# A change to a kernel

A Trainium2 kernel in Tile. Each change is traced through the code before it is run; then its result is given, and at the end why.

## The inputs

From the reference program:

~~~python
D_MODEL = 2048
BATCH = 1
SEQ = 256
DEPTH = 1
CHUNK = 64
HEAD_DIM = 128
D_MIX = D_MODEL
W_A = 6 * HEAD_DIM
W_B = 6 * HEAD_DIM
N_POOL_GROUPS = 4
POOL_WINDOWS = (2, 4, 8, 16)
G_C = HEAD_DIM
W_C = N_POOL_GROUPS * G_C
D_IN_TOT = 3 * W_A + 2 * W_B + W_C
K_SHORT = 3
K_CONFORMER = 31
K_FFN = 3
D_FF = 5632
RMS_EPS = 1e-6
LN_EPS = 1e-5
kernel_name = "hybrid_conv_pool_streaming_trunk"
_drawn_inputs = setup_inputs
def setup_inputs(seed: int = 0) -> dict:
    key = jax.random.key(seed)
    ks = jax.random.split(key, 20)
    f32 = jnp.float32
    nrm = lambda k, shape, scale: jax.random.normal(k, shape, f32) * scale
    gain = lambda k, shape: 1.0 + 0.05 * jax.random.normal(k, shape, f32)
    return {
        "x": jax.random.normal(ks[0], (BATCH, SEQ, D_MODEL), f32),
        "norm_mix_pre": gain(ks[1], (DEPTH, D_MODEL)),
        "norm_mix_post": gain(ks[2], (DEPTH, D_MODEL)),
        "norm_ffn_pre": gain(ks[3], (DEPTH, D_MODEL)),
        "norm_ffn_post": gain(ks[4], (DEPTH, D_MODEL)),
        "w_in": nrm(ks[5], (DEPTH, D_MODEL, D_IN_TOT), D_MODEL ** -0.5),
        "conv_a_w": nrm(ks[6], (DEPTH, K_SHORT, W_A), K_SHORT ** -0.5),
        "conv_b_w": nrm(ks[7], (DEPTH, K_CONFORMER, W_B), K_CONFORMER ** -0.5),
        "conv_b_bias": nrm(ks[8], (DEPTH, W_B), 0.01),
        "ln_b_gain": gain(ks[9], (DEPTH, W_B)),
        "ln_b_bias": nrm(ks[10], (DEPTH, W_B), 0.01),
        "pool_w": nrm(ks[11], (DEPTH, N_POOL_GROUPS, G_C, G_C), G_C ** -0.5),
        "pool_scale": 1.0 + 0.1 * jax.random.normal(ks[12], (DEPTH, W_C), f32),
        "w_out": nrm(ks[13], (DEPTH, D_MIX, D_MODEL), D_MIX ** -0.5),
        "w_up": nrm(ks[14], (DEPTH, D_MODEL, 2 * D_FF), D_MODEL ** -0.5),
        "conv_ffn_w": nrm(ks[15], (DEPTH, K_FFN, 2 * D_FF), K_FFN ** -0.5),
        "conv_ffn_bias": nrm(ks[16], (DEPTH, 2 * D_FF), 0.01),
        "w_down": nrm(ks[17], (DEPTH, D_FF, D_MODEL), D_FF ** -0.5),
    }
def setup_inputs(seed=0):
    import zlib
    import numpy as np
    out = dict(_drawn_inputs(seed))
    spreads = {}
    factors = {'conv_b_bias': 6.861, 'ln_b_gain': 2.693, 'ln_b_bias': 22.232, 'conv_ffn_bias': 6.916}
    for name, (base, spread) in spreads.items():
        noise = np.random.default_rng([zlib.crc32(name.encode()), seed]).standard_normal(out[name].shape)
        drawn = base * np.exp(spread * noise) if base else spread * noise
        out[name] = __import__('jax').numpy.asarray(drawn.astype(out[name].dtype))
    for name, factor in factors.items():
        out[name] = (out[name] * factor).astype(out[name].dtype)
    return out
~~~

## The kernel

This version passes the check below. Parts that the changes do not touch are left out, as marked.

~~~python
from contextlib import ExitStack
import concourse.bass as bass
import concourse.tile as tile
from concourse import mybir
from concourse.masks import make_identity
from concourse._compat import with_exitstack
F32 = mybir.dt.float32
F32R = mybir.dt.float32r
BF16 = mybir.dt.bfloat16
AF = mybir.ActivationFunctionType
ALU = mybir.AluOpType
P = 128
T = 256
D = 2048
KD = D // P
N_HEADS = 6
N_POOL = 4
K_B = 31
KF = 44
RMS_EPS = 1e-6
LN_EPS = 1e-5
WINDOWS = (2, 4, 8, 16)
_FIELDS = [
    ("g_mix", KD), ("g_post", KD), ("g_ffn", KD), ("ca", 3 * N_HEADS), ("cb", K_B * N_HEADS),
    ("cbb", N_HEADS), ("lng", N_HEADS), ("lnb", N_HEADS), ("ps", N_POOL), ("cf", 3 * 2 * KF),
    ("cfb", 2 * KF),
]
_AT, _n = {}, 0
for _name, _w in _FIELDS:
    _AT[_name] = _n
    _n += _w
NV = _n
GROUP_IN, GROUP_OUT, GROUP_UP = 4, 8, 8
IN_PAIRS = (
    [("head", i, (18 + i, 24 + i)) for i in range(N_HEADS)]
    + [("pool", g, (30 + g, 31 + g)) for g in range(0, N_POOL, 2)]
    + [
        x
        for i in range(0, N_HEADS, 2)
        for x in (
            ("cv", i, (6 + i, 12 + i)),
            ("cv", i + 1, (7 + i, 13 + i)),
            ("b", i, (i, i + 1)),
        )
    ]
)
IN_ORDER = [m for _, _, pair in IN_PAIRS for m in pair]
OUT_ORDER = [12, 13, 14, 15] + list(range(0, 12))
UP_ORDER = [x for j in range(KF) for x in (j, KF + j)]
# ... lines 50 to 57 stand in the diff
    const = ctx.enter_context(tc.tile_pool(name="const", bufs=1))
    units = ctx.enter_context(tc.tile_pool(name="units", bufs=5))
    psum = ctx.enter_context(tc.tile_pool(name="psum", bufs=3, space=bass.MemoryType.PSUM))
    psmall = ctx.enter_context(tc.tile_pool(name="psmall", bufs=2, space=bass.MemoryType.PSUM))
    stat = ctx.enter_context(tc.tile_pool(name="stat", bufs=2))
    stream = (
        [w_in[i] for i in range(68)]
        + [w_out[i] for i in range(32)]
        + [w_up[i] for i in range(176)]
# ... lines 67 to 76 stand in the diff
    def load(i, pieces=1):
# ... lines 78 to 95 stand in the diff
    done = [0]
    def ahead(i, fn=None):
        todo = range(done[0], min(i + AHEAD + 1, len(stream)))
        done[0] = max(done[0], todo.stop)
        for j in todo:
            split_hi(j)
            if fn:
                fn()
                fn = None
# ... lines 105 to 153 stand in the diff
    keep_busy(10)
# ... lines 155 to 177 stand in the diff
        return ps[:, :2]
    def token_rsqrt(parts_, count, eps, name):
        return rsqrt(squares_by_token(parts_, name), 2, count, eps, name)
# ... lines 181 to 187 stand in the diff
        return ps[:, :T]
# ... lines 189 to 208 stand in the diff
                c = slice(kk * P, (kk + 1) * P)
                args = (whi[:, c], wlo[:, c], ht[:, order[k]], k == 0, k == KD - 1)
                if wide:
# ... lines 212 to 223 stand in the diff
        pss = []
        for m in range(n // 4):
            ps = banks(f"{name}{m}")
            pss += [ps[:, j].rearrange("p (j t) -> p j t", j=2) for j in range(2)]
        rows = 8 // n
# ... lines 229 to 235 stand in the diff
                for m in range(n):
                    c = slice((kk * n + m) * P, (kk * n + m + 1) * P)
                    product(
# ... lines 239 to 245 stand in the diff
        return t[:, :, : 2 * T].rearrange("p k (j t) -> p k j t", j=2)
    def twice(t):
# ... lines 248 to 253 stand in the diff
            if not first:
# ... lines 255 to 261 stand in the diff
            pin(nc.scalar.activation(ht[:, k, 0], xT[:, k], AF.Copy, scale=v(gain, k)))
        def make_lo(k, ht, gain):
            pin(nc.vector.scalar_tensor_tensor(
# ... lines 265 to 287 stand in the diff
        loading[0] = False
        y_t = padded(mix, "y_t")
# ... lines 290 to 379 stand in the diff
            def spread():
# ... lines 381 to 449 stand in the diff
                if i == N_HEADS - 1:
                    layer_norm()
            elif kind == "pool":
                for j in range(2):
                    pool_group(i + j, ps[:, j])
            elif kind == "cv":
# ... lines 456 to 501 stand in the diff
            stats["m_y"] = m
        for m in range(GROUP_OUT, KD - 2, 2):
            out_tiles(m, mm_pair(u0, f"o{m}", y_t, OUT_ORDER))
# ... lines 505 to 516 stand in the diff
        pin(nc.vector.scalar_tensor_tensor(
# ... lines 518 to 524 stand in the diff
        ahead(u0)
        pin(nc.scalar.activation(yo[:, KD - 1], last, AF.Copy, scale=v("g_post", KD - 1)))
        h2 = padded(const, "h2", tag="ht")
        sum_2 = const.tile([P, T], F32, name="sum_2")
        def scale_y(kg, ks=None):
            ks = ks or slice(2 * kg, 2 * kg + 2)
            r = r_y[:, None, :].to_broadcast([P, ks.stop - ks.start, T])
            pin(nc.vector.tensor_tensor(yo[:, ks], yo[:, ks], r, ALU.mult))
        def add_x(kg, ks=None):
            ks = ks or slice(2 * kg, 2 * kg + 2)
            pin(nc.vector.tensor_tensor(xT[:, ks], xT[:, ks], yo[:, ks], ALU.add))
            for k in range(ks.start, ks.stop):
                make_hi(k, h2, "g_ffn")
        def parts_of(kg):
            for k in (2 * kg, 2 * kg + 1):
                make_lo(k, h2, "g_ffn")
        def weave(k):
            ahead(u0 + k, lambda: elementwise(k))
        def elementwise(k):
            kg, odd = divmod(k, 2)
            if k == 0:
                for j in range(2):
                    scale_y(0, slice(j, j + 1))
                    add_x(0, slice(j, j + 1))
                    make_lo(j, h2, "g_ffn")
            if not odd:
                if kg < 7:
                    scale_y(kg + 1)
                    add_x(kg + 1)
            else:
                if kg < 7:
                    parts_of(kg + 1)
                sq = mixt.tile([P, 2, T], F32, tag="sq", name=f"sq2{kg}")
                pin(nc.scalar.activation(sq, xT[:, 2 * kg : 2 * kg + 2], AF.Square))
# ... lines 559 to 565 stand in the diff
    with tc.tile_pool(name="ffn", bufs=1) as ffn, tc.tile_pool(name="ffnt", bufs=2) as ffnt:
        g_hi = ffn.tile([P, KF, T], F32R, name="g_hi")
        g_lo = ffn.tile([P, KF, T], F32R, name="g_lo")
        r2_bc = ffn.tile([P, T], F32, name="r2_bc")
        def scales():
            r_2 = token_rsqrt([sum_2], D, RMS_EPS, "x2")
            later(1, lambda: nc.scalar.activation(r2_bc, over_partitions(r_2, "x2"), AF.Copy))
            for i, n in enumerate((1, 2, 4, 6)):
                later(n, lambda i=i: gate(i, first[i]))
        later(1, scales)
        blocks = {}
        def transpose_blocks(c):
            t = units.tile([P, 4, T], F32, tag="raw", bufs=4, name=f"blocks{c}")
            blocks[c] = t
            tc.keep_in_program_order(nc.vector.transpose(
                t.rearrange("p k t -> p (k t)"),
                xT[:, 4 * c : 4 * c + 4].rearrange("p k t -> p (k t)"),
            ))
        def move_blocks(c, a):
            for b in range(4):
                src = blocks[c].rearrange("p k (h t) -> p (k h) t", h=2)
                dst = xT[:, 4 * c : 4 * c + 4].rearrange("p k (h t) -> p (k h) t", h=2)
                nc.sync.dma_start(
                    dst[32 * b : 32 * b + 32, :, 32 * a : 32 * a + 32],
                    src[32 * a : 32 * a + 32, :, 32 * b : 32 * b + 32],
                )
        def conv3(u, m, name):
            cf = lambda k: v("cf", k * 2 * KF + m)
            a = ffnt.tile([P, T], F32, tag=name, name=f"{name}{m}")
            nc.scalar.activation(a, u, AF.Identity, scale=cf(2), bias=v("cfb", m))
            for s in (1, 2):
                nc.vector.scalar_tensor_tensor(
                    a[:, s:], u[:, : T - s], cf(2 - s), a[:, s:], ALU.mult, ALU.add
                )
            return a
        def gate(j, ps):
            u = ffnt.tile([P, 2, T], F32, tag="u", name=f"u{j}")
            if ps.shape[-1] == T:
                nc.vector.tensor_tensor(u, ps, twice(r2_bc), ALU.mult)
            else:
                nc.scalar.activation(u, ps[:, :, T:], AF.Copy)
                nc.vector.tensor_tensor(u, ps[:, :, :T], u, ALU.add)
                nc.vector.tensor_tensor(u, u, twice(r2_bc), ALU.mult)
            a = conv3(u[:, 0], j, "cg")
            nc.scalar.activation(a, a, AF.Silu)
            b = conv3(u[:, 1], KF + j, "cv")
            nc.gpsimd.tensor_tensor(a, a, b, ALU.mult)
            nc.scalar.activation(g_hi[:, j], a, AF.Copy)
            nc.vector.tensor_tensor(g_lo[:, j], a, g_hi[:, j].bitcast(F32), ALU.subtract)
        n_first = GROUP_UP // 2
        for j in range(n_first, KF):
            ps = mm_pair(u0, f"gv{j}", h2, wide=True)
            u0 += 4
            if j == n_first:
                later(4, lambda ps=ps: gate(n_first, ps))
            elif j == n_first + 1:
                later(1, lambda ps=ps: gate(n_first + 1, ps))
            else:
                gate(j, ps)
            if 4 <= j < 28:
                c, at = divmod(j - 4, 6)
                if at == 0:
                    transpose_blocks(c)
                elif at < 5:
                    move_blocks(c, at - 1)
        tail_sb = const.tile([P, 4, D], F32, tag="ht", name="tail_sb")
        yg = [tail_sb[:, h] for h in range(2)]
        g_post, junk = tail_sb[:, 2], tail_sb[:, 3]
        nc.scalar.dma_start(g_post, g_row.to_broadcast([P, D]))
        ssq = [stat.tile([P, 4], F32, name=f"ssq{h}", tag=f"ssq{h}") for h in range(2)]
        def mm_rows(u, kg, pss, halves=(0, 1)):
            ahead(u)
            whi, wlo = parts[u]
            for j in range(2):
                k = 2 * kg + j
                w1, w2 = whi[:, j * 512 : (j + 1) * 512], wlo[:, j * 512 : (j + 1) * 512]
                for h in halves:
                    s = slice(h * P, (h + 1) * P)
                    nc.tensor.matmul(pss[h], g_hi[:, k, s], w1, start=(k == 0), stop=False)
                    nc.tensor.matmul(pss[h], g_hi[:, k, s], w2, start=False, stop=False)
                    nc.tensor.matmul(pss[h], g_lo[:, k, s], w1, start=False, stop=(k == KF - 1))
        def square_block(nb, h, ps):
            c = slice(nb * 512, (nb + 1) * 512)
            nc.scalar.activation(
                junk[:, c], ps, AF.Square, accum_out=ssq[h][:, nb : nb + 1]
            )
        def gain_block(nb, h, ps):
            c = slice(nb * 512, (nb + 1) * 512)
            nc.vector.tensor_tensor(yg[h][:, c], ps, g_post[:, c], ALU.mult)
        n_kg = KF // 2
        tail = 4
        for nb in range(4):
            pair = banks(f"d{nb}")
            ps = [pair[:, h] for h in range(2)]
            for kg in range(n_kg - (tail if nb == 3 else 0)):
                mm_rows(u0 + nb * n_kg + kg, kg, ps)
# ... lines 662 to 666 left out
        for h in range(2):
            s = stat.tile([P, 1], F32, tag="s1", name=f"s{h}")
            nc.vector.tensor_reduce(s, ssq[h][:, :3], mybir.AxisListType.X, ALU.add)
            m = stat.tile([P, 1], F32, tag="m3", name=f"mean3{h}")
            nc.vector.tensor_scalar(m, s, 1.0 / D, RMS_EPS, ALU.mult, ALU.add)
            mean3.append(m)
        def x2(h, k, n):
            return xT[:, k : k + n, h * P : (h + 1) * P]
        def by_tile(t):
            return t.rearrange("p (k c) -> p k c", c=P)
        for h in range(2):
            for kg in range(n_kg - tail, n_kg):
                mm_rows(u0 + 3 * n_kg + kg, kg, ps, (h,))
            square_block(3, h, ps[h])
            m = stat.tile([P, 1], F32, tag="m1", name=f"m_f{h}")
            nc.vector.tensor_scalar(
                m, ssq[h][:, 3:4], 1.0 / D, mean3[h], ALU.mult, ALU.add
            )
            r = stat.tile([P, 1], F32, tag="r1", name=f"r_f{h}")
            nc.gpsimd.tensor_tensor(r, m, mhalf[:, :1], ALU.pow)
            gain_block(3, h, ps[h])
            for k, n in ((0, 4), (4, 4), (8, 4), (12, 4)):
                c = slice(k * P, (k + n) * P)
                y = by_tile(yg[h][:, c])
                if k == 8:
                    nc.scalar.activation(y, y, AF.Copy, scale=r)
                    nc.gpsimd.tensor_tensor(y, y, x2(h, k, n), ALU.add)
                else:
                    nc.vector.scalar_tensor_tensor(y, y, r, x2(h, k, n), ALU.mult, ALU.add)
                nc.sync.dma_start(out[h * P : (h + 1) * P, c], yg[h][:, c])
def _lay_out(np, i):
    f = np.ascontiguousarray
    x = i["x"].reshape(T, D)
    xt = f(x.reshape(T, 4, 4, P).transpose(1, 3, 2, 0).reshape(4, P, 4 * T))
    cols = lambda a, n: a.reshape(-1, n, P).transpose(2, 0, 1).reshape(P, -1)
    vec = f(np.concatenate([
        cols(i["norm_mix_pre"][0], KD), cols(i["norm_mix_post"][0], KD),
        cols(i["norm_ffn_pre"][0], KD), cols(i["conv_a_w"][0], N_HEADS),
        cols(i["conv_b_w"][0], N_HEADS), cols(i["conv_b_bias"][0], N_HEADS),
        cols(i["ln_b_gain"][0], N_HEADS), cols(i["ln_b_bias"][0], N_HEADS),
# ... lines 707 to 709 left out
    def by_columns(w, order, group, rows=None):
        t = w.reshape(KD, P, -1, P)
# ... lines 712 to 714 left out
        head = t[:, :, order[:group]].reshape(KD // n, n, P, group, P).transpose(0, 2, 1, 3, 4)
        tail = t[:, :, order[group:]].reshape(2, 8, P, -1, P).transpose(3, 0, 2, 1, 4)
        return f(np.concatenate([head.reshape(-1, P, 1024), tail.reshape(-1, P, 1024)]))
    w_down = i["w_down"][0].reshape(KF // 2, 2, P, 4, 512).transpose(3, 0, 2, 1, 4)
    return {
        "xt": xt, "vec": vec, "g_row": f(i["norm_ffn_post"]), "pool_w": f(i["pool_w"][0]),
        "w_in": by_columns(i["w_in"][0], IN_ORDER, GROUP_IN),
        "w_out": by_columns(i["w_out"][0], NATURAL[:KD], GROUP_OUT, OUT_ORDER),
# ... lines 723 to 725 left out
def kernel(**inputs):
# ... lines 727 to 732 left out
    for name, a in laid.items():
        arrays[f"in_{name}"] = a
        args.append(nc.dram_tensor(f"in_{name}", a.shape, mybir.dt.from_np(a.dtype), kind="ExternalInput").ap())
    args.append(nc.dram_tensor("out_0", (T, D), F32, kind="ExternalOutput").ap())
# ... lines 737 to 739 left out
    return np.asarray(r.results[0]["out_0"]).reshape(1, T, D)
~~~

## The check

Each version is built for the chip and then run in the instruction-level simulator with its race detector on. The run must end, and the outputs must be finite and agree with the reference within bounds. A version can fail by a data race, a semaphore race, a deadlock, NaN or inf, wrong values, a read of memory that it has not written, or a refusal by the build. The simulator fills memory that was never written with NaN and refuses most reads of bytes that still belong to an earlier tile. Tile gives a tile its slot at its first write; tiles of one tag take their slots in the order in which the code first writes them, while other ready work may be reordered; a deadlock over slots is found when the kernel is built.

## Change 1, to the kernel above

~~~diff
--- before.py
+++ after.py
@@ -50,8 +50,8 @@
 NATURAL = list(range(KF))
 PAD = 8
 AHEAD = 4
-POOL_TAPS = 8
-PACE = {"head": 5, "pool": 4, "cv": 4, "b": 5}
+SLOT, SPLIT, TAP = 11.2, 4.9, 1.65
+LOAD = {"head": 2.8, "pool": 3.2, "cv": 3.2, "b": 2.8}
 @with_exitstack
 def trunk_kernel(ctx: ExitStack, tc, xt, vec, g_row, pool_w, w_in, w_out, w_up, w_down, out):
     nc = tc.nc
@@ -67,10 +67,20 @@
         + [w_down[i] for i in range(88)]
     )
     raws, parts = {}, {}
-    pinned, loading = [False], [True]
+    pinned, loading = [True], [True]
     def pin(ins, where=pinned):
         if where[0]:
             tc.keep_in_program_order(ins)
+        return ins
+    class InOrder:
+        def __init__(self, engine):
+            self.engine = engine
+        def __getattr__(self, name):
+            issue = getattr(self.engine, name)
+            return lambda *a, **kw: pin(issue(*a, **kw))
+    tensor, vector, scalar, gpsimd = (
+        InOrder(e) for e in (nc.tensor, nc.vector, nc.scalar, nc.gpsimd)
+    )
     def cut(pieces):
         n = 1024 // pieces
         return [slice(c * n, (c + 1) * n) for c in range(pieces)]
@@ -78,18 +88,22 @@
         raws[i] = units.tile([P, 1024], F32, tag="raw", bufs=4, name=f"raw{i}")
         for s in cut(pieces):
             pin(nc.sync.dma_start(raws[i][:, s], stream[i][:, s]), loading)
-    def split_hi(i, pieces=1):
+    def split_hi(i, pieces=1, ahead=None):
         if i not in raws:
             load(i)
         hi = units.tile([P, 1024 + PAD], F32R, tag="whi", name=f"whi{i}")[:, :1024]
         lo = units.tile([P, 1024 + PAD], F32R, tag="wlo", name=f"wlo{i}")[:, :1024]
         parts[i] = (hi, lo)
-        for s in cut(pieces):
+        for j, s in enumerate(cut(pieces)):
+            if ahead:
+                ahead(j)
             pin(nc.scalar.activation(hi[:, s], raws[i][:, s], AF.Copy))
-    def split_lo(i, pieces=1):
+    def split_lo(i, pieces=1, ahead=None):
         raw = raws.pop(i)
         hi, lo = parts[i]
-        for s in cut(pieces):
+        for j, s in enumerate(cut(pieces)):
+            if ahead:
+                ahead(j)
             pin(nc.vector.tensor_tensor(
                 lo[:, s], raw[:, s], hi[:, s].bitcast(F32), ALU.subtract
             ))
@@ -105,49 +119,61 @@
             split_lo(j)
         if fn:
             fn()
-    background, late = [], []
-    clock, closed = [0], [False]
-    def run_background(n):
-        while n > 0 and background and not closed[0]:
-            background.pop(0)()
-            n -= 1
-    def later(n, fn):
-        late.append((clock[0] + n, fn))
-    def tick():
+    background, late, waiting = [], [], []
+    clock, closed, credit = [0], [False], [0.0]
+    def work(cost, fn):
+        background.append((cost, fn))
+    def later(n, fn, cost=0):
+        late.append((clock[0] + n, fn, cost))
+    def begin(u):
+        ahead(u)
         clock[0] += 1
+        credit[0] = min(credit[0], 0) + SLOT - SPLIT
         due = [e for e in late if e[0] <= clock[0]]
         for e in due:
             late.remove(e)
+            credit[0] -= e[2]
             e[1]()
+        while waiting:
+            evacuate = waiting.pop(0)
+            credit[0] -= evacuate[0]
+            evacuate[1]()
+        while background and not closed[0] and credit[0] >= background[0][0]:
+            cost, fn = background.pop(0)
+            credit[0] -= cost
+            fn()
     def finish_background():
         while background or late:
-            run_background(len(background))
+            while background and not closed[0]:
+                background.pop(0)[1]()
             if late:
                 late.pop(0)[1]()
     xT = const.tile([P, KD, T], F32, name="xT")
     vec_sb = const.tile([P, NV], F32, name="vec_sb")
     n_first = 3 * KD
-    def load_x(k, n):
+    def load_x(k, n, engine=nc.sync):
         src = xt[k // 4][:, (k % 4) * T : (k % 4 + n) * T]
-        pin(nc.sync.dma_start(xT[:, k : k + n].rearrange("p k t -> p (k t)"), src), loading)
+        pin(engine.dma_start(xT[:, k : k + n].rearrange("p k t -> p (k t)"), src), loading)
     load_x(0, 1)
-    nc.scalar.dma_start(vec_sb[:, :n_first], vec[:, :n_first])
+    scalar.dma_start(vec_sb[:, :n_first], vec[:, :n_first])
+    load_x(1, 1, nc.scalar)
+    load_x(2, 2, nc.scalar)
     load(0, 2)
-    load_x(1, 1)
-    for c in range(1, 4):
+    load(1, 2)
+    for c in range(2, 4):
         load_x(2 * c, 2)
         load(c)
     idle = const.tile([P, P], BF16, name="idle")
-    nc.vector.memset(idle, 0.0)
+    vector.memset(idle, 0.0)
     table = const.tile([P, 1], F32, name="table")
-    nc.scalar.activation(table, idle[:, :1], AF.Copy)
+    scalar.activation(table, idle[:, :1], AF.Copy)
     def banks(name):
         return psum.tile([P, 2, 512], F32, tag="mm", name=name)
     def keep_busy(n):
         warm = banks("warm")[:, 0]
         for _ in range(n):
             tc.keep_in_program_order(
-                nc.tensor.matmul(
+                tensor.matmul(
                     warm, idle, idle[:, None, :].to_broadcast([P, 4, P]), start=True, stop=True
                 )
             )
@@ -155,23 +181,23 @@
     def v(name, i):
         return vec_sb[:, _AT[name] + i : _AT[name] + i + 1]
     ones = const.tile([P, P], F32, name="ones")
-    nc.gpsimd.memset(ones, 1.0)
+    gpsimd.memset(ones, 1.0)
     ident = const.tile([P, P], F32, name="ident")
     make_identity(nc, ident)
     mhalf = const.tile([P, 2], F32, name="mhalf")
-    nc.gpsimd.memset(mhalf, -0.5)
+    gpsimd.memset(mhalf, -0.5)
     def rsqrt(ssq, n, count, eps, name):
         m = stat.tile([P, n], F32, tag=f"m{n}", name=f"m_{name}")
         pin(nc.vector.tensor_scalar(m, ssq, 1.0 / count, eps, ALU.mult, ALU.add))
         r = stat.tile([P, n], F32, tag=f"r{n}", name=f"r_{name}")
-        nc.gpsimd.tensor_tensor(r, m, mhalf[:, :n], ALU.pow)
+        gpsimd.tensor_tensor(r, m, mhalf[:, :n], ALU.pow)
         return r
     def squares_by_token(parts_, name):
         ps = psmall.tile([P, 512], F32, tag="small", name=f"ss_{name}")
         cols = [(t, o) for t in parts_ for o in range(0, t.shape[-1], T)]
         for h in range(2):
             for n, (t, o) in enumerate(cols):
-                nc.tensor.matmul(
+                tensor.matmul(
                     ps[:, h : h + 1], t[:, o + h * P : o + (h + 1) * P], ones[:, :1],
                     start=(n == 0), stop=(n == len(cols) - 1),
                 )
@@ -181,7 +207,7 @@
     def over_partitions(r, name):
         ps = psmall.tile([P, 512], F32, tag="small", name=f"bc_{name}")
         for h in range(2):
-            nc.tensor.matmul(
+            tensor.matmul(
                 ps[:, h * P : (h + 1) * P], r[:, h : h + 1].to_broadcast([P, P]), ident,
                 start=True, stop=True,
             )
@@ -189,20 +215,20 @@
     def product(ps, w_hi, w_lo, h, opens, last):
         terms = ((w_hi, h[:, 0]), (w_hi, h[:, 1]), (w_lo, h[:, 0]))
         for n, (w, x) in enumerate(terms):
-            nc.tensor.matmul(
+            tensor.matmul(
                 ps, w, x, start=opens and n == 0, stop=last and n == 2, skip_group_check=True
             )
     def wide_product(ps, w_hi, w_lo, h, opens, last):
         def by_lo():
-            nc.tensor.matmul(ps[:, :T], w_lo, h[:, 0], start=False, stop=False)
+            tensor.matmul(ps[:, :T], w_lo, h[:, 0], start=False, stop=False)
         if last:
             by_lo()
-        nc.tensor.matmul(ps, w_hi, h, start=opens, stop=last)
+        tensor.matmul(ps, w_hi, h, start=opens, stop=last)
         if not last:
             by_lo()
     def mm_column(u0, ps, ht, order=NATURAL, wide=False):
         for h in range(2):
-            ahead(u0 + h)
+            begin(u0 + h)
             whi, wlo = parts.pop(u0 + h)
             for kk in range(8):
                 k = 8 * h + kk
@@ -212,12 +238,9 @@
                     wide_product(ps, *args)
                 else:
                     product(ps[:, :T], *args)
-            tick()
-    def mm_pair(u0, name, ht, order=NATURAL, between=None, wide=False):
+    def mm_pair(u0, name, ht, order=NATURAL, wide=False):
         ps = banks(name)
         mm_column(u0, ps[:, 0], ht, order, wide)
-        if between:
-            between()
         mm_column(u0 + 2, ps[:, 1], ht, order, wide)
         return ps if wide else ps[:, :, :T]
     def mm_group(u0, name, ht, n, before, order=NATURAL):
@@ -229,7 +252,7 @@
         for u in range(KD // rows):
             for kk in range(rows):
                 before(rows * u + kk)
-            ahead(u0 + u)
+            begin(u0 + u)
             whi, wlo = parts.pop(u0 + u)
             for kk in range(rows):
                 k = rows * u + kk
@@ -239,7 +262,6 @@
                         pss[m // 2][:, m % 2], whi[:, c], wlo[:, c], ht[:, order[k]],
                         k == 0 and m % 2 == 0, k == KD - 1,
                     )
-            tick()
         return pss
     def padded(pool, name, **kw):
         t = pool.tile([P, KD, 2 * T + PAD], F32R, name=name, **kw)
@@ -248,6 +270,7 @@
         return t[:, None, :].to_broadcast([P, 2, T])
     with tc.tile_pool(name="mix", bufs=1) as mix, tc.tile_pool(name="mixt", bufs=2) as mixt:
         h1 = padded(const, "h1", tag="ht")
+        stats = {}
         sum_x = mix.tile([P, 512], F32, tag="sum", name="sum_x")
         def square_sum(src, total, first, name):
             sq = total
@@ -255,7 +278,7 @@
                 sq = mixt.tile([P, 512], F32, tag="sq", name=name)
             pin(nc.scalar.activation(sq, src, AF.Square))
             if not first:
-                nc.gpsimd.tensor_tensor(total, total, sq, ALU.add)
+                gpsimd.tensor_tensor(total, total, sq, ALU.add)
         def two(t, kg):
             return t[:, 2 * kg : 2 * kg + 2].rearrange("p k t -> p (k t)")
         def make_hi(k, ht, gain):
@@ -265,23 +288,36 @@
                 ht[:, k, 1], xT[:, k], v(gain, k), ht[:, k, 0].bitcast(F32),
                 ALU.mult, ALU.subtract,
             ))
+        def step(n):
+            ks = (2 * n, 2 * n + 1)
+            if n:
+                for k in ks:
+                    make_hi(k, h1, "g_mix")
+                split_hi(n, 2 if n < 3 else 1)
+                for k in ks:
+                    make_lo(k, h1, "g_mix")
+                split_lo(n, 2 if n < 3 else 1)
+            else:
+                split_hi(0, 2, ahead=lambda j: make_hi(j, h1, "g_mix"))
+                split_lo(0, 2, ahead=lambda j: make_lo(j, h1, "g_mix"))
+            if 0 < n < 5:
+                load_x(2 * n + 6, 2)
+            square_sum(two(xT, n), sum_x, n == 0, f"sqx{n}")
+            done[0] = n + 1
+        def scales_a():
+            stats["rx"] = token_rsqrt([sum_x], D, RMS_EPS, "x")
         def start(k):
-            make_hi(k, h1, "g_mix")
-            make_lo(k, h1, "g_mix")
-            if k == 0:
-                split_hi(0, 2)
-                split_lo(0, 2)
-                done[0] = 1
-            kg = k // 2
-            if k % 2:
-                if 0 < kg < 5:
-                    load_x(2 * kg + 6, 2)
-                square_sum(two(xT, kg), sum_x, kg == 0, f"sqx{kg}")
+            if k % 2 == 0:
+                for n in range(done[0], min(k // 2 + AHEAD + 1, KD // 2)):
+                    step(n)
+            if k == KD - 4:
+                later(2, scales_a)
+                later(3, lambda: token_scales())
         first = mm_group(0, "in", h1, GROUP_IN, start)
         edge = mix.tile([P, N_POOL, 16], F32, name="edge")
         for g, w in enumerate(WINDOWS):
             for t in range(w - 1):
-                nc.gpsimd.memset(edge[:, g, t : t + 1], float(w) / (t + 1))
+                gpsimd.memset(edge[:, g, t : t + 1], float(w) / (t + 1))
         pin(nc.sync.dma_start(vec_sb[:, n_first:], vec[:, n_first:]), loading)
         pw_sb = mix.tile([P, N_POOL, P], F32, name="pw_sb")
         pin(nc.sync.dma_start(pw_sb, pool_w.rearrange("g c d -> c g d")), loading)
@@ -290,90 +326,73 @@
         yo = mix.tile([P, KD, T], F32, name="yo")
         glu6 = mix.tile([P, N_HEADS, T], F32, name="glu6")
         acc6 = mix.tile([P, N_HEADS, 2, T], F32, name="acc6")
-        accp = mix.tile([P, 2, T], F32, name="accp")
-        stats = {}
+        totals = [mix.tile([P, T], F32, name=f"lnt{j}") for j in range(2)]
         def token_scales():
             bc = over_partitions(stats["rx"], "x")
             r_bc = mix.tile([P, T], F32, name="r_bc")
-            nc.scalar.activation(r_bc, bc, AF.Copy)
+            scalar.activation(r_bc, bc, AF.Copy)
             rr_bc = mix.tile([P, T], F32, name="rr_bc")
-            nc.scalar.activation(rr_bc, bc, AF.Square)
+            scalar.activation(rr_bc, bc, AF.Square)
             stats["r"], stats["rr"] = r_bc, rr_bc
         def keep(k, y):
-            nc.scalar.activation(y_t[:, k, 0], y, AF.Copy)
-            nc.vector.tensor_tensor(y_t[:, k, 1], y, y_t[:, k, 0].bitcast(F32), ALU.subtract)
+            scalar.activation(y_t[:, k, 0], y, AF.Copy)
+            vector.tensor_tensor(y_t[:, k, 1], y, y_t[:, k, 0].bitcast(F32), ALU.subtract)
         def tmp(name):
             return mixt.tile([P, T], F32, tag="t", bufs=7, name=name)
         heads = {}
         def head_glu(i, ps):
             vg = mixt.tile([P, 2, T], F32, tag="vg", name=f"vg{i}")
-            nc.vector.tensor_tensor(vg, ps, twice(stats["r"]), ALU.mult)
-            nc.scalar.activation(vg[:, 1], vg[:, 1], AF.Sigmoid)
+            vector.tensor_tensor(vg, ps, twice(stats["r"]), ALU.mult)
+            scalar.activation(vg[:, 1], vg[:, 1], AF.Sigmoid)
             glu = glu6[:, i]
-            nc.gpsimd.tensor_tensor(glu, vg[:, 0], vg[:, 1], ALU.mult)
+            gpsimd.tensor_tensor(glu, vg[:, 0], vg[:, 1], ALU.mult)
             acc = [acc6[:, i, j] for j in range(2)]
             cb = lambda s: v("cb", (K_B - 1 - s) * N_HEADS + i)
-            nc.scalar.activation(acc[0], glu, AF.Identity, scale=cb(0), bias=v("cbb", i))
-            nc.scalar.activation(acc[1], glu, AF.Copy, scale=cb(1))
+            def open_():
+                scalar.activation(
+                    acc[0], glu, AF.Identity, scale=cb(0), bias=v("cbb", i)
+                )
+                scalar.activation(acc[1], glu, AF.Copy, scale=cb(1))
             def tap(s):
                 a, o = acc[s % 2], s - s % 2
-                nc.vector.scalar_tensor_tensor(
+                vector.scalar_tensor_tensor(
                     a[:, o:], glu[:, : T - o], cb(s), a[:, o:], ALU.mult, ALU.add
                 )
             def close():
-                nc.gpsimd.tensor_tensor(
+                gpsimd.tensor_tensor(
                     acc[0][:, 1:], acc[0][:, 1:], acc[1][:, : T - 1], ALU.add
                 )
-            ap = accp[:, i % 2]
-            base = K_B - POOL_TAPS
-            def pool_tap(s):
-                if s == base:
-                    nc.scalar.activation(ap, glu, AF.Copy, scale=cb(s))
-                    return
-                o = s - base
-                p = tmp(f"p{i}_{s}")
-                nc.scalar.activation(p[:, : T - o], glu[:, : T - o], AF.Copy, scale=cb(s))
-                nc.gpsimd.tensor_tensor(ap[:, o:], ap[:, o:], p[:, : T - o], ALU.add)
-            def pool_close():
-                nc.gpsimd.tensor_tensor(
-                    acc[1][:, base - 1 :], acc[1][:, base - 1 :], ap[:, : T - base + 1], ALU.add
-                )
-            def both(s):
-                tap(s)
-                if s - 2 < POOL_TAPS:
-                    pool_tap(base + s - 2)
-                if s - 2 == POOL_TAPS:
-                    pool_close()
-            for s in range(2, base):
-                background.append(lambda s=s: both(s))
-            background.append(close)
+                if i:
+                    a = heads[0][0] if i == 1 else totals[0]
+                    gpsimd.tensor_tensor(totals[0], a, acc[0], ALU.add)
             heads[i] = acc
+            later(2, open_)
+            for s in range(2, K_B):
+                work(TAP, lambda s=s: tap(s))
+            work(0, close)
         def layer_norm():
             acc = [heads[i][0] for i in range(N_HEADS)]
             sq = [heads[i][1] for i in range(N_HEADS)]
-            tot = [mix.tile([P, T], F32, name=f"lnt{j}") for j in range(2)]
+            tot = totals
             def mean():
-                for i in range(1, N_HEADS):
-                    a = acc[0] if i == 1 else tot[0]
-                    nc.gpsimd.tensor_tensor(tot[0], a, acc[i], ALU.add)
                 closed[0] = True
-                later(2, mean_product)
+                later(3, mean_product)
             def mean_product():
                 ps = psmall.tile([P, 512], F32, tag="small", name="ln_mean")
-                nc.tensor.matmul(ps[:, :T], ones, tot[0], start=True, stop=True)
+                tensor.matmul(ps[:, :T], ones, tot[0], start=True, stop=True)
                 mu = mix.tile([P, T], F32, name="mu")
-                nc.scalar.activation(mu, ps[:, :T], AF.Copy, scale=1.0 / (N_HEADS * P))
+                scalar.activation(mu, ps[:, :T], AF.Copy, scale=1.0 / (N_HEADS * P))
                 stats["mu"] = mu
                 closed[0] = False
             def centre(i):
-                nc.vector.tensor_tensor(acc[i], acc[i], stats["mu"], ALU.subtract)
-                nc.scalar.activation(sq[i], acc[i], AF.Square)
+                vector.tensor_tensor(acc[i], acc[i], stats["mu"], ALU.subtract)
+                scalar.activation(sq[i], acc[i], AF.Square)
                 if i:
                     a = sq[0] if i == 1 else tot[1]
-                    nc.gpsimd.tensor_tensor(tot[1], a, sq[i], ALU.add)
+                    gpsimd.tensor_tensor(tot[1], a, sq[i], ALU.add)
             def variance():
                 closed[0] = True
-                later(2, variance_product)
+                later(3, variance_product)
             def variance_product():
                 stats["rl"] = token_rsqrt([tot[1]], N_HEADS * P, LN_EPS, "ln")
                 later(1, spread)
@@ -381,69 +400,71 @@
                 stats["ln"] = over_partitions(stats["rl"], "ln")
                 closed[0] = False
             def finish(i):
-                nc.vector.tensor_tensor(acc[i], acc[i], stats["ln"], ALU.mult)
-                nc.scalar.activation(
+                vector.tensor_tensor(acc[i], acc[i], stats["ln"], ALU.mult)
+                scalar.activation(
                     acc[i], acc[i], AF.Silu, scale=v("lng", i), bias=v("lnb", i)
                 )
                 keep(N_HEADS + i, acc[i])
-            background.append(mean)
+            work(0, mean)
             for i in range(N_HEADS):
-                background.append(lambda i=i: centre(i))
-            background.append(variance)
+                work(TAP, lambda i=i: centre(i))
+            work(0, variance)
             for i in range(N_HEADS):
-                background.append(lambda i=i: finish(i))
+                work(2 * TAP, lambda i=i: finish(i))
         def pool_group(g, u):
             w = WINDOWS[g]
             pad = 16
             up = mixt.tile([P, pad + T], F32, tag="up", name=f"up{g}")
-            nc.gpsimd.memset(up[:, :pad], 0.0)
-            nc.vector.tensor_tensor(up[:, pad:], u, stats["r"], ALU.mult)
+            gpsimd.memset(up[:, :pad], 0.0)
+            vector.tensor_tensor(up[:, pad:], u, stats["r"], ALU.mult)
             s, step, at = up, 1, 0
             while step < w:
                 n = mixt.tile([P, pad + T], F32, tag="t", bufs=7, name=f"win{g}_{step}")
                 at += step
-                nc.gpsimd.tensor_tensor(
+                gpsimd.tensor_tensor(
                     n[:, at:], s[:, at:], s[:, at - step : pad + T - step], ALU.add
                 )
                 s, step = n, 2 * step
             def close():
-                nc.vector.tensor_tensor(
+                vector.tensor_tensor(
                     s[:, pad : pad + w - 1], s[:, pad : pad + w - 1], edge[:, g, : w - 1],
                     ALU.mult,
                 )
                 pooled = tmp(f"pooled{g}")
-                nc.vector.scalar_tensor_tensor(
+                vector.scalar_tensor_tensor(
                     pooled, s[:, pad:], 1.0 / w, up[:, pad:], ALU.mult, ALU.subtract
                 )
-                later(2, lambda: product(pooled))
+                later(4, lambda: product(pooled), 2)
             def product(pooled):
                 ps = psmall.tile([P, 512], F32, tag="small", name=f"pool{g}")
-                nc.tensor.matmul(ps[:, :T], pw_sb[:, g], pooled, start=True, stop=True)
+                tensor.matmul(ps[:, :T], pw_sb[:, g], pooled, start=True, stop=True)
                 k = 2 * N_HEADS + g
-                nc.scalar.activation(y_t[:, k, 0], ps[:, :T], AF.Copy, scale=v("ps", g))
-                nc.vector.scalar_tensor_tensor(
+                scalar.activation(y_t[:, k, 0], ps[:, :T], AF.Copy, scale=v("ps", g))
+                vector.scalar_tensor_tensor(
                     y_t[:, k, 1], ps[:, :T], v("ps", g), y_t[:, k, 0].bitcast(F32),
                     ALU.mult, ALU.subtract,
                 )
-            later(2, close)
+            later(3, close, 3)
         def short_conv(i, ps):
             ca = lambda k: v("ca", k * N_HEADS + i)
             cv = tmp(f"cv{i}")
-            nc.vector.tensor_tensor(cv, ps[:, 0], stats["rr"], ALU.mult)
-            nc.vector.tensor_tensor(cv, ps[:, 1], cv, ALU.mult)
+            vector.tensor_tensor(cv, ps[:, 0], stats["rr"], ALU.mult)
+            vector.tensor_tensor(cv, ps[:, 1], cv, ALU.mult)
             a = tmp(f"sa{i}")
-            nc.scalar.activation(a, cv, AF.Copy, scale=ca(2))
-            for s in (1, 2):
-                nc.vector.scalar_tensor_tensor(
-                    a[:, s:], cv[:, : T - s], ca(2 - s), a[:, s:], ALU.mult, ALU.add
-                )
+            scalar.activation(a, cv, AF.Copy, scale=ca(2))
             stats[f"a{i}"] = a
+            def taps():
+                for s in (1, 2):
+                    vector.scalar_tensor_tensor(
+                        a[:, s:], cv[:, : T - s], ca(2 - s), a[:, s:], ALU.mult, ALU.add
+                    )
+            later(1, taps, 2 * TAP)
         def short_gate(i, ps):
             br = mixt.tile([P, 2, T], F32, tag="vg", name=f"br{i}")
-            nc.vector.tensor_tensor(br, ps, twice(stats["r"]), ALU.mult)
+            vector.tensor_tensor(br, ps, twice(stats["r"]), ALU.mult)
             for j in range(2):
-                nc.gpsimd.tensor_tensor(br[:, j], br[:, j], stats.pop(f"a{i + j}"), ALU.mult)
-                keep(i + j, br[:, j])
+                gpsimd.tensor_tensor(br[:, j], br[:, j], stats.pop(f"a{i + j}"), ALU.mult)
+            later(2, lambda: [keep(i + j, br[:, j]) for j in range(2)], 2 * TAP)
         def evacuate(kind, i, ps):
             if kind == "head":
                 head_glu(i, ps)
@@ -456,46 +477,38 @@
                 short_conv(i, ps)
             else:
                 short_gate(i, ps)
+        def wait_for(kind, i, ps):
+            waiting.append((LOAD[kind], lambda: evacuate(kind, i, ps)))
         u0 = 8
-        waiting = [(kind, i, ps) for (kind, i, _), ps in zip(IN_PAIRS, first)]
-        def scales_a():
-            stats["rx"] = token_rsqrt([sum_x], D, RMS_EPS, "x")
-        later(1, scales_a)
-        later(2, token_scales)
-        def between(kind):
-            while waiting:
-                evacuate(*waiting.pop(0))
-            run_background(PACE[kind])
+        for (kind, i, _), ps in zip(IN_PAIRS, first):
+            later(1, lambda kind=kind, i=i, ps=ps: evacuate(kind, i, ps), LOAD[kind])
         for kind, i, _ in IN_PAIRS[GROUP_IN // 2 :]:
-            ps = mm_pair(u0, f"in_{kind}{i}", h1, between=lambda: between(kind))
+            ps = mm_pair(u0, f"in_{kind}{i}", h1)
             u0 += 4
-            waiting.append((kind, i, ps))
-            between(kind)
+            wait_for(kind, i, ps)
         sum_y = mix.tile([P, 2, T], F32, tag="sum", name="sum_y")
         last_sq = mix.tile([P, T], F32, name="last_sq")
         def out_tiles(m, ps, n=2):
             sq = sum_y
             if m:
                 sq = mixt.tile([P, 2, T], F32, tag="sq", name=f"sqy{m}")
-            nc.scalar.activation(sq[:, :n], ps[:, :n], AF.Square)
+            scalar.activation(sq[:, :n], ps[:, :n], AF.Square)
             if m:
-                nc.gpsimd.tensor_tensor(sum_y[:, :n], sum_y[:, :n], sq[:, :n], ALU.add)
+                gpsimd.tensor_tensor(sum_y[:, :n], sum_y[:, :n], sq[:, :n], ALU.add)
             for j in range(n):
-                nc.scalar.activation(
+                scalar.activation(
                     yo[:, m + j], ps[:, j], AF.Copy, scale=v("g_post", m + j)
                 )
         def mixing(k):
-            if k == 9:
+            if k == 10:
                 finish_background()
-            else:
-                run_background(4)
         pss = mm_group(u0, "o", y_t, GROUP_OUT, mixing, OUT_ORDER)
         u0 += 16
         for n, ps in enumerate(pss):
             out_tiles(2 * n, ps)
         def most_squares():
             m = stat.tile([P, 2], F32, tag="m2y", name="m_y15")
-            nc.vector.tensor_scalar(
+            vector.tensor_scalar(
                 m, squares_by_token([sum_y.rearrange("p j t -> p (j t)")], "y15"),
                 1.0 / D, RMS_EPS, ALU.mult, ALU.add,
             )
@@ -505,12 +518,12 @@
             u0 += 4
         ps = banks("o14")
         mm_column(u0, ps[:, 0], y_t, OUT_ORDER)
-        out_tiles(KD - 2, ps[:, :1, :T], 1)
-        later(1, most_squares)
-        last = ps[:, 1, :T]
-        mm_column(u0 + 2, ps[:, 1], y_t, OUT_ORDER)
+        later(1, lambda: out_tiles(KD - 2, ps[:, :1, :T], 1))
+        later(2, most_squares)
+        last = banks("o15")[:, 0]
+        mm_column(u0 + 2, last, y_t, OUT_ORDER)
+        last = last[:, :T]
         u0 += 4
-        pinned[0] = True
         pin(nc.scalar.activation(last_sq, last, AF.Square))
         m_y = stat.tile([P, 2], F32, tag="m2", name="m_y")
         ps = squares_by_token([last_sq], "y")
@@ -518,7 +531,7 @@
             m_y, ps, 1.0 / D, stats["m_y"], ALU.mult, ALU.add
         ))
         r = stat.tile([P, 2], F32, tag="r2", name="r_y")
-        nc.gpsimd.tensor_tensor(r, m_y, mhalf, ALU.pow)
+        gpsimd.tensor_tensor(r, m_y, mhalf, ALU.pow)
         keep_busy(5)
         r_y = over_partitions(r, "y")
         keep_busy(8)
@@ -559,7 +572,7 @@
                 for j in range(2):
                     a = (sq[:, 0], sum_2)[kg > 0]
                     if kg or j:
-                        nc.gpsimd.tensor_tensor(sum_2, a, sq[:, j], ALU.add)
+                        gpsimd.tensor_tensor(sum_2, a, sq[:, j], ALU.add)
         first = mm_group(u0, "up", h2, GROUP_UP, weave)
         u0 += 16
         pinned[0] = False
~~~

### Trace

1. The diff, hunk by hunk.
- Constants: `POOL_TAPS` and `PACE` go; `SLOT`, `SPLIT`, `TAP` and `LOAD` arrive as costs.
- `pinned` starts True; `InOrder` wraps four engines so that their instructions keep program order.
- `split_hi` and `split_lo` take `ahead` callbacks; tags `raw` (4 slots), `whi` and `wlo` (5 slots).
- `tick` and `run_background` become `begin(u)` with a credit.
- Initial loads: x tiles 1 to 3 move to the scalar queue.
- `mm_column` and `mm_group` call `begin` before each unit; `between` goes.
- `step(n)` builds h1 and splits unit n; `scales_a` and `token_scales` are queued from `start`.
- `head_glu`: `accp` goes, the opening writes of `acc6` move into `open_`, taps go to `work`; a running sum goes to `totals`.
- Layer norm, pooling and short conv: new delays and costs.
- `evacuate` now goes through `waiting` and `late`; the last output column has its own `mm` tile, `o15`.

2. Do the start loads cover what `step` reads? x0, x1, x2-3, x4-5 and x6-7 are loaded first. `if 0 < n < 5: load_x(2 * n + 6, 2)` gives x8-9 at n=1 and x14-15 at n=4. Step 4 reads x8-9 and step 7 reads x14-15. Each load is issued before its reader, so this closes.

3. Can `whi` run out under pinned order? At k=0, `range(0, 5)` makes steps 0 to 4, five units in five slots. Then `begin(0)` calls `ahead(0)` with `range(5, 5)`, which is empty. At k=2, step 5 wants unit 0's slot, whose matmuls stand earlier in program order. At k=6 step 7 is made. From u=4, `ahead(4)` makes unit 8. For `raw`, raw4 follows `split_lo(0)`, the last read of raw0. No cycle appears here.

4. PSUM. `mm` has 3 slots of 2 banks and `small` 2 slots of one bank: 8 banks, the total the Trainium skill's PSUM page gives. `warm` takes the first slot, `in` the second and `in_head2` the third; `in_head3` reuses `warm`. `in_head4` needs the `in` tile, whose evacuations are emitted in the next unit after the group. This closes.

5. The clock. `clock[0] += 1` happens once per `begin`. The first group has KD // rows = 16 // 2 = 8 units, so the clock is 8 after it. At k = KD - 4 = 12, before `begin(6)`, it is 6. So `scales_a` is due at 8 (`begin(7)`) and `token_scales` at 9. `sum_x` has had all eight squares issued by u=3.

6. Is `stats["r"]` written before `head_glu` reads it? After the group, `later(1, lambda kind=kind...)` queues heads 0 and 1 for clock 9. `token_scales` was appended earlier and is also due at 9. `due` keeps list order, so `token_scales` runs first. This closes.

7. Are the accumulators opened before the taps? The code reads:
`later(2, open_)`
`for s in range(2, K_B): work(TAP, lambda s=s: tap(s))`
`open_` contains the only full writes in `head_glu`: `acc[0]` from `cb(0)` with bias and `acc[1]` from `cb(1)`. `tap(s)` reads `a[:, o:]` and writes it back. The taps enter `background` at once, with no condition on `open_`. Only credit and `closed` can hold them.

8. Credit at clock 9, `begin(8)`: `min(credit, 0) + SLOT - SPLIT` = 0 + 11.2 - 4.9 = 6.3. The due entries take 0, 2.8 and 2.8, leaving 0.7. Both heads register `open_` for 9 + 2 = 11. `waiting` is empty, since `wait_for` is first called after `mm_pair` for head 2 returns. The head of `background` costs 1.65, and 0.7 is less, so no tap runs in this unit.

9. Clock 10, `begin(9)`, second unit of the same `mm_column`: credit = min(0.7, 0) + 6.3 = 6.3. `late` holds two entries due at 11, so none fires. `waiting` is still empty and `closed[0]` is False. The loop runs: 6.3 >= 1.65 issues tap 2 of head 0, then 4.65 issues tap 3, then 3.0 issues tap 4, and 1.35 stops it.

10. What does tap 2 read? `a = acc[0]`, o = 2, so its addend is `acc6[:, 0, 0, 2:]`. Does an earlier line write it? `acc6` is a fresh `mix` tile; `head_glu` before this point writes `vg` and `glu6` only, and the former opening writes are now inside `open_`. Tap 3 likewise reads `acc6[:, 0, 1, 2:]`. Nothing has written those bytes. Vector order cannot help, as `open_` is issued only in `begin(10)`, at clock 11.

11. What follows? At clock 11 `open_` overwrites both accumulators whole, so taps 2, 3 and 4 of head 0 are lost as well. Even if the unwritten read passed, head 0's convolution would lack three of 31 taps. Head 1 is shielded by head 0's remaining 26 taps.

12. Remaining places. `o15` separates the last column from o14, whose evacuation now runs during unit u0 + 2. `totals[0]` is first written at i=1 from `heads[0][0]`, before later adds. In layer norm, `mean` sets `closed` and `mean_product` opens it after 3 units or in `finish_background`. In `short_gate`, `keep` is delayed by 2 while `br` sits in a two-slot tag; its readers are emitted before a third `vg` tile. No earlier certain fault appears.

13. Weighing. The tap before `open_` follows from fixed build-time arithmetic, so it occurs on every schedule. Its first effect is a vector read of `acc6` bytes that no instruction has written, filled with NaN by the simulator. The lost taps would come later as wrong values. The forecast is a failure on a read of never-written memory, with NaN on the way as the nearest alternative.

Verdict before the run: it reads memory that it has not written, or goes out of bounds (chance of passing: 4 in 100).

### Result

The version read memory that it had not written, or went out of bounds.

~~~text
RuntimeError: Attempt to read data for sbuf tensor acc6_483 (id: 65) accessed memory that's uninitialized
~~~

## Trying a fix

Steps 7 to 10 found it: `acc6_483` is `acc6`, read by head 0's tap 2 at clock 10, before `later(2, open_)` fires. The two queues share no order. Queuing `open_` through `work`, ahead of its taps, supplies one for every head and also in `finish_background`.

~~~diff
--- before.py
+++ after.py
@@ -367,5 +367,5 @@
                     gpsimd.tensor_tensor(totals[0], a, acc[0], ALU.add)
             heads[i] = acc
-            later(2, open_)
+            work(0, open_)
             for s in range(2, K_B):
                 work(TAP, lambda s=s: tap(s))
~~~

`background` is taken only from its front, so both opening writes precede every tap of that head, whatever the credit. The taps, `close` and `mean` keep their order. The entry costs 0 and takes no new tile; `open_` may be issued in the unit of its evacuation, but `glu` is written earlier in program order. A fault hidden behind this one, in the new delays or the pinned order, is the remaining risk; the printed slot rotations appear to close. Chance of passing: 84 in 100.

The patched version passed the check.

The run confirms that with `work(0, open_)` the version passes the whole check; it was not run on a chip. The patch cures the fault. It gives up the fixed two-unit delay: head 0's `open_` is released in `begin(8)`, the unit of its evacuation, since a credit of 0.7 covers a cost of 0, and head 1's waits behind head 0's taps and `close`. No other printed place shows this slip. No run tested the change's other hunks alone.

## Why change 1 failed

The rule comes from the check: memory must be written before it is read, and a tap reads its accumulator as an addend. In the original kernel the opening activations were issued inside `head_glu` before any tap was queued. A chip would be harmed by the failing version's own order (not run): `open_` later overwrites both accumulators and discards three taps.

The trace in hindsight. Steps 7 to 10 decided it and hold: two queues, then the credit run by hand until three taps come one unit before `open_`. The result settles that unwritten bytes of `acc6` are met before any wrong value. Step 11's lost taps have the same cause, and the patched version's queue order removes them. The trace named no separate second fault, and the run of the patched version showed none. No deciding step rested on left-out lines.

To carry over. When a change moves an accumulator's opening write into a deferred queue, compute the release point of that write and of its first in-place reader, especially when one queue goes by clock and the other by credit.
